# A change to a kernel

A Trainium2 kernel in raw Bass. Each change is traced through the code before it is run; then its result is given, and at the end why.

## The inputs

From the reference program:

~~~python
D_MODEL = 1024
BATCH = 1
SEQ = 1024
DEPTH = 1
DEC_BATCH = 1
DEC_SEQ = 512
PAST_LEN = 128
D_MIX = D_MODEL
HEAD_DIM = 64
CONV_W = 3 * D_MIX // 8
FOURIER_W = D_MIX // 4
SGU_W = D_MIX - CONV_W - FOURIER_W
CONV_HEADS = CONV_W // HEAD_DIM
FOURIER_GROUPS = FOURIER_W // HEAD_DIM
SGU_HEADS = SGU_W // HEAD_DIM
CONV_K = 3
CHUNK = 128
IN_W = 3 * CONV_W + FOURIER_W + 2 * SGU_W
SPLITS = (CONV_W, 2 * CONV_W, 3 * CONV_W, 3 * CONV_W + FOURIER_W, 3 * CONV_W + FOURIER_W + SGU_W)
N_EXPERTS = 16
CAPACITY_FACTOR = 2
D_EXPERT = D_MODEL
N_MOD = 6
EPS = 1e-6
kernel_name = 'hybrid_parallel_conv_fourier_sgu_ec_moe_encoder'
_drawn_inputs = setup_inputs
def setup_inputs(seed: int = 0) -> dict:
    key = jax.random.key(seed)
    ks = jax.random.split(key, 24)
    nrm = jax.random.normal
    f32 = jnp.float32
    return {
        'x_prompt': nrm(ks[0], (BATCH, SEQ, D_MODEL), f32),
        'x_sample': nrm(ks[1], (DEC_BATCH, DEC_SEQ, D_MODEL), f32),
        'c_prompt': nrm(ks[2], (BATCH, D_MODEL), f32),
        'c_sample': nrm(ks[3], (DEC_BATCH, D_MODEL), f32),
        'w_ada': nrm(ks[4], (DEPTH, D_MODEL, N_MOD * D_MODEL), f32) * (0.5 * D_MODEL ** -0.5),
        'b_ada': nrm(ks[5], (DEPTH, N_MOD * D_MODEL), f32) * 0.02,
        'g_mix': 1.0 + 0.02 * nrm(ks[6], (DEPTH, D_MODEL), f32),
        'w_in': nrm(ks[7], (DEPTH, D_MODEL, IN_W), f32) * D_MODEL ** -0.5,
        'conv_w': nrm(ks[8], (DEPTH, CONV_K, CONV_W), f32) * CONV_K ** -0.5,
        'g_sgu': 1.0 + 0.02 * nrm(ks[9], (DEPTH, SGU_W), f32),
        'w_spatial': nrm(ks[10], (DEPTH, SGU_HEADS, CHUNK, CHUNK), f32) * CHUNK ** -0.5,
        'b_spatial': 1.0 + 0.02 * nrm(ks[11], (DEPTH, SGU_HEADS, CHUNK), f32),
        'g_grp': 1.0 + 0.02 * nrm(ks[12], (DEPTH, D_MIX), f32),
        'w_out': nrm(ks[13], (DEPTH, D_MIX, D_MODEL), f32) * D_MIX ** -0.5,
        'g_ffn': 1.0 + 0.02 * nrm(ks[14], (DEPTH, D_MODEL), f32),
        'w_router': nrm(ks[15], (DEPTH, D_MODEL, N_EXPERTS), f32) * D_MODEL ** -0.5,
        'w_gate': nrm(ks[16], (DEPTH, N_EXPERTS, D_MODEL, D_EXPERT), f32) * D_MODEL ** -0.5,
        'w_up': nrm(ks[17], (DEPTH, N_EXPERTS, D_MODEL, D_EXPERT), f32) * D_MODEL ** -0.5,
        'w_down': nrm(ks[18], (DEPTH, N_EXPERTS, D_EXPERT, D_MODEL), f32) * D_EXPERT ** -0.5,
        'g_final': 1.0 + 0.02 * nrm(ks[19], (D_MODEL,), f32),
    }
def setup_inputs(seed=0):
    import zlib
    import numpy as np
    out = dict(_drawn_inputs(seed))
    spreads = {}
    factors = {'g_mix': 5.952,
     'g_sgu': 8.0,
     'b_spatial': 8.0,
     'g_grp': 8.0,
     'g_ffn': 8.0,
     'g_final': 2.829}
    for name, (base, spread) in spreads.items():
        noise = np.random.default_rng([zlib.crc32(name.encode()), seed]).standard_normal(out[name].shape)
        drawn = base * np.exp(spread * noise) if base else spread * noise
        out[name] = __import__('jax').numpy.asarray(drawn.astype(out[name].dtype))
    for name, factor in factors.items():
        out[name] = (out[name] * factor).astype(out[name].dtype)
    return out
~~~

## The kernel

This version passes the check below. Parts that the changes do not touch are left out, as marked.

~~~python
import itertools
import numpy as np
import concourse.bass as bass
from concourse import mybir
P = 128
D = 1024
KB = D // P
W = (1024, 512)
BASE = (0, W[0])
TOK = sum(W)
NT = TOK // P
GT = 4
# ... lines 13 to 16 left out
CONV_W, FOUR_W, SGU_W = 384, 256, 384
HD = 64
N_SGU = SGU_W // HD
COL = {"zb": 0, "zc": CONV_W, "za": 2 * CONV_W, "zf": 3 * CONV_W, "zu": 3 * CONV_W + FOUR_W,
# ... lines 21 to 24 left out
CAP = CAP_P + CAP_S
CAPS = (CAP_P, CAP_S)
AW = 256
N_ADA = 4
RS, SR = 3, 4
# ... lines 30 to 32 left out
SPL = 6
# ... lines 34 to 40 left out
V_C, V_GMIX, V_GGRP, V_CONV, V_GSGU, V_N = 0, 16, 24, 32, 41, 44
IDX_TILE = 2
HALF_AT = 32
NORMS = (2, 0, 1)
BLOCKS = (range(0, 3), range(3, 5), range(5, 8))
SPLIT_ORDER = [b for k in NORMS for b in BLOCKS[k]]
ROUTER = {2: (("tokens", 5), ("blocks", 6)), 3: (("logits", 6),), 4: (("tokens", 6), ("blocks", 7)), 5: (("logits", 7),),
          6: (("tokens", 7),)}
SOFTMAX_STEP, AFF_STEP = 6, 8
# ... lines 50 to 68 stand in the diff
    out = []
    for s in range(2):
        for kind, i in z_steps(s):
            if kind == "ada":
                out.append(("ada", i))
            elif kind in COL:
                out.append(("wi", s, kind, i))
                if s == 0 and (kind, i) in WO_AHEAD:
                    out.append(("wo", WO_AHEAD[kind, i]))
# ... lines 78 to 82 left out
def bank_events():
# ... lines 84 to 88 left out
    def job(*key):
        opened(*key)
        filled(*key)
# ... lines 92 to 103 left out
    for kind, i in FIRST:
# ... lines 105 to 107 left out
    for kind, i in FIRST:
        opened(kind, 0, i, 1)
    job("mod", 1)
    x_blocks(0, 0, 4, 8)
    x_blocks(0, 1, 4, 6)
    for kind, i in FIRST:
        filled(kind, 0, i, 0)
    x_blocks(0, 1, 6, 8)
    for kind, i in FIRST:
        filled(kind, 0, i, 1)
# ... lines 118 to 127 stand in the diff
                        job("ab", s, par, q)
            elif kind == "vt":
                for g in range(NG[s]):
                    job("vt", s, i, g)
            elif kind == "sv":
                for b in range(3):
                    for g in range(NG[s]):
                        job("sv", s, b, g)
            elif kind == "ssq":
                job("ssq", s, i)
# ... lines 138 to 216 left out
    home, before, user, now_open, left = {}, {}, {}, set(), {b: -1 for b in range(8)}
# ... lines 218 to 226 left out
        elif key in ADA_HALF:
# ... lines 228 to 257 left out
def encoder_kernel(nc, a, y_p, y_s):
    K = 1024
    base = (nc.sbuf_base + 63) // 64 * 64
    def at(name, offset, shape, dt=F32):
        return nc.alloc_sbuf_tensor_at(name, [P] + shape, dt, offset=base + int(offset))
    def pair(name, offsets, shape, dt=F32):
        return [at(f"{name}{s}", offsets[s] * K, shape(W[s]), dt) for s in range(2)]
    hT = pair("hT", (0, 32), lambda w: [2, KB, w], F32R)
# ... lines 266 to 272 stand in the diff
    wo = at("wo", 96 * K, [KB, 2, D], F32R)
    xg = pair("xg", (128, 0), lambda w: [w // GW, GT, D])
    ht_a = [[at(f"ht_a{s}{n}", o * K, [GW]) for n, o in enumerate(offs)] for s, offs in enumerate(((160, 162), (176, 178)))]
# ... lines 276 to 288 left out
    wraw = at("wraw", 184 * K, [RS, D])
# ... lines 290 to 326 left out
    def small(name, shape, dt=F32):
        t = at(name, top[0], shape, dt)
        n = 4
        for x in shape:
            n *= x
        top[0] += (n + 31) // 32 * 32
        return t
# ... lines 334 to 337 left out
    VT = small("VT", [V_N])
    silc = small("silc", [16])
    modT = small("modT", [2, 2, 4, 2])
    gsm = small("gsm", [2, 2, 2, 2])
    ssx = small("ssx", [NT])
    rsx = small("rsx", [NT])
    ssv = small("ssv", [NT])
    rsy = small("rsy", [NT, 3])
    ss2 = small("ss2", [NT])
    rs2 = small("rs2", [NT])
    ssf = small("ssf", [NT])
    rsf = small("rsf", [NT])
    sel = small("sel", [NE])
# ... lines 351 to 356 stand in the diff
    rowg = small("rowg", [2, NE], U32)
    halfrow = small("halfrow", [1])
    rowy = small("rowy", [1], U32)
    ssr = small("ssr", [2])
    gcur = small("gcur", [2])
    icur = small("icur", [2], U32)
    iscat = small("iscat", [2], U32)
    smax = small("smax", [TL[0], 1])
    ssh = small("ssh", [2])
    tick = small("tick", [2])
    assert base + top[0] <= nc.sbuf_usable_end, (base + top[0], nc.sbuf_usable_end)
    ps = nc.alloc_psum_tensor("ps", [P, 8, GW], F32)
# ... lines 369 to 373 left out
    def sems(*names):
        return [sem(n) for n in names]
# ... lines 376 to 379 left out
    home, before = bank_plan(events)
# ... lines 381 to 386 left out
    bank_filled = sem("bank_filled")
    drained = {"act": sem("bank_drained_by_act"), "dve": sem("bank_drained_by_dve"),
               "dve_sums": sem("bank_of_sums_drained"), "dve_mod": sem("bank_of_mod_drained")}
    def wait_filled(eng, *key):
        eng.wait_ge(bank_filled, index[key] + 1)
    def wait_drained(eng, *key):
        eng.wait_ge(drained[drainer[key]], nth[key])
    def bank(*key):
        return ps[:, home[key], :]
    def ada_bank(*key):
        return bank(*key)[:, AW * ADA_HALF[key]:AW * (ADA_HALF[key] + 1)]
# ... lines 398 to 402 left out
    raw_n = {c: n for n, c in enumerate(stream)}
    split_n = {c: n for n, c in enumerate(c for c in stream if c[0] in ("wi", "wo"))}
    ring = [c for c in stream if c[0] == "wi"]
    ring_n = {c: n for n, c in enumerate(ring)}
# ... lines 407 to 413 stand in the diff
    def wait_used(eng, c):
        wait_filled(eng, c[2], c[1], c[3], NG[c[1]] - 1)
    def split_may_go(c, ahead):
        if ahead[0] == "wo":
            return raw_n[ahead] <= raw_n[c] + 1
        early = ring_n[ahead] < ring_n[c] + SR and ahead[1] == c[1]
        return early and all(x[0] != "ada" for x in stream[raw_n[c]:raw_n[ahead] - RS + 1])
# ... lines 421 to 425 left out
            wait_filled(eng, "lg", *((s, t - 1) if t else (s - 1, TL[s - 1] - 1)))
    def wait_lgt_free(eng, s, t):
# ... lines 428 to 434 stand in the diff
    mod_out = [sem(f"mod_out{i}") for i in range(2)]
    xr_in = [sem(f"xr_in{i}") for i in range(2)]
# ... lines 437 to 439 left out
    xe_in, scattered, late_rounds = sems("xe_in", "scattered", "late_rounds")
    sp_tick, pool_tick = sems("sp_tick", "pool_tick")
    dve_step, act_step = sems("dve_step", "act_step")
    ones_set, silw_zero, silc_ready, silw_ready = sems("ones_set", "silw_zero", "silc_ready", "silw_ready")
    ssx_ready, var_x, std_x, xn_ready = sems("ssx_ready", "var_x", "std_x", "xn_ready")
    gsm_ready, ht_mod, hT_hi, hT_lo = sems("gsm_ready", "ht_mod", "hT_hi", "hT_lo")
    var_v, std_v, v_ready, conv_done = sems("var_v", "std_v", "v_ready", "conv_done")
    y_hi, y_lo, sq_done, sq_added, std_y, rsy_ready = sems("y_hi", "y_lo", "sq_done", "sq_added", "std_y", "rsy_ready")
    gsf_ready, x2_ready, ss2_ready, std_2, h2_ready, h2_first, x2_first, half_sum = sems(
        "gsf_ready", "x2_ready", "ss2_ready", "std_2", "h2_ready", "h2_first", "x2_first", "half_sum")
    sel_ready, wrt_in, exp_in, exp_out, aff_ready, topk_ready, routed = sems(
        "sel_ready", "wrt_in", "exp_in", "exp_out", "aff_ready", "topk_ready", "routed")
    w_hi, w_split = sems("w_hi", "w_split")
    t_filled, t_hi, t_lo = sems("t_filled", "t_hi", "t_lo")
    gu_filled, lo_copied, gu_summed = sems("gu_filled", "lo_copied", "gu_summed")
    silu_done, hid_done, hid_hi, hid_lo = sems("silu_done", "hid_done", "hid_hi", "hid_lo")
    d_used, ysl_copied, ye_sum, ye_ready, ye_free = sems("d_used", "ysl_copied", "ye_sum", "ye_ready", "ye_free")
    gate_cur, idx_cur, first_rows, prompt_in, prompt_hi, prompt_lo = sems(
        "gate_cur", "idx_cur", "first_rows", "prompt_in", "prompt_hi", "prompt_lo")
    ssf_ready, var_f, std_f, rsf_ready, fin_ready = sems("ssf_ready", "var_f", "std_f", "rsf_ready", "fin_ready")
    accg_in, rows_sum, ssr_ready, var_r, std_r, rows_ready, rows_out, root_set = sems(
# ... lines 461 to 486 left out
    with nc.Block() as block:
        @block.sync
        def _(sp):
# ... lines 490 to 495 left out
            def load_stream(n):
                c = stream[n]
                if n >= RS:
                    last = stream[n - RS]
# ... lines 500 to 509 stand in the diff
                if c[0] == "ada":
                    j, k = c[1] // KB, c[1] % KB
                    src = w_ada[P * k:P * (k + 1), D * (2 + j):D * (3 + j)]
                elif c[0] == "wi":
                    col = COL[c[2]] + P * c[3]
                    src = w_in[:, col:col + P].rearrange("(k p) n -> p k n", p=P)
                    slot = slot.rearrange("p (k n) -> p k n", k=KB)
                elif c[0] == "wo":
# ... lines 518 to 522 left out
                sp.dma_start(slot, src).then_inc(ws_in[n % RS], 16)
# ... lines 524 to 606 left out
        @block.gpsimd
        def _(pool):
            pool.memset(ones[:, :], 1.0).then_inc(ones_set, 1)
# ... lines 610 to 632 stand in the diff
                pool.tensor_copy(icur[:, :], rowg[:, :, bass.ds(e, 1)].rearrange("p a b -> p (a b)")
                                 ).then_inc(idx_cur, 1)
                pool.wait_ge(idx_cur, copies)
# ... lines 636 to 640 left out
            def scatter(e, copies):
# ... lines 642 to 646 left out
                pool.indirect_dma_start(acc_d, bass.IndirectOffsetOnAxis(ap=iscat[:, 0:1], axis=0), ye[:, 0, :],
                                        None, compute_op=ALU.add).then_inc(scattered, 16)
                pool.indirect_dma_start(acc_d, bass.IndirectOffsetOnAxis(ap=iscat[0:CAP_S, 1:2], axis=0),
                                        ye[0:CAP_S, 1, :], None, compute_op=ALU.add).then_inc(scattered, 16)
# ... lines 651 to 690 left out
        def _(act):
# ... lines 692 to 697 left out
            def drain(ins, *key):
                assert drainer[key] == "act"
                ins.then_inc(drained["act"], 1)
            def split_hi(c):
                n = raw_n[c]
                act.wait_ge(ws_in[n % RS], 16 * (n // RS + 1))
# ... lines 704 to 719 left out
                act.activation(dst, wraw[:, n % RS, :], ACT.Copy).then_inc(ws_hi, 1)
# ... lines 721 to 732 left out
            act.activation(silc[:, :], VT[:, V_C:V_C + 16], ACT.Silu).then_inc(silc_ready, 1)
            act.wait_ge(silc_ready, 1)
# ... lines 735 to 747 left out
            def hT_drains(s, g, pairs):
                act.wait_ge(gsm_ready, 2 if pairs.stop <= 2 else 4)
                cols = slice(GW * g, GW * (g + 1))
                for i in pairs:
# ... lines 752 to 756 left out
                    step(act.activation(tmp, bank("hT", s, g, 2 * i), ACT.Identity, bias=shift_of(s, 2 * i),
                                        scale=scale_of(s, 2 * i)))
                    after_step()
                    drain(act.activation(hT[s][:, 0, 2 * i, cols], tmp, ACT.Copy), "hT", s, g, 2 * i)
                    act.wait_ge(ht_mod, n + 1)
                    act.activation(hT[s][:, 0, 2 * i + 1, cols], ht_d[s][n % 2][:, :], ACT.Copy).then_inc(hT_hi, 1)
# ... lines 763 to 780 left out
            def mixers(s):
# ... lines 782 to 785 left out
                for g in range(NG[s]):
                    cols = slice(GW * g, GW * (g + 1))
                    for kind, i in FIRST:
                        wait_filled(act, kind, s, i, g)
                        drain(act.activation(zfT[s][:, i, cols], bank(kind, s, i, g), ACT.Copy), kind, s, i, g)
# ... lines 791 to 796 stand in the diff
                        act.activation(r, r, ACT.Sqrt).then_inc(std_v, 1)
                        if s:
                            for j in range(2, GT):
                                act.wait_ge(h2_out[j], 16 * TL[0] // GT)
                    for g in range(NG[s]):
                        cols = slice(GW * g, GW * (g + 1))
                        if kind == "zc":
# ... lines 804 to 806 left out
                            drain(act.activation(zca[s][:, cols], bank("zc", s, i, g), ACT.Copy), "zc", s, i, g)
                        if kind == "zu":
# ... lines 809 to 812 left out
                            drain(act.activation(Y[s][:, 5 + i, cols], bank("zu", s, i, g), ACT.Gelu_apprx_tanh),
                                  "zu", s, i, g)
                        if kind == "zv":
# ... lines 816 to 819 left out
                            drain(act.activation(vF[s][:, m % 2, :], bank("zv", s, i, g), ACT.Gelu_apprx_tanh),
                                  "zv", s, i, g)
                        if kind == "vt":
# ... lines 823 to 825 left out
                            drain(act.activation(v[s][:, GT * g:GT * (g + 1), P * i:P * (i + 1)],
                                                 bank("vt", s, i, g).rearrange("p (a n) -> p a n", a=GT), ACT.Copy),
                                  "vt", s, i, g)
                    if kind == "ab":
                        if s:
                            act.wait_ge(h2_ready, T0[1])
                        for par in range(2):
# ... lines 833 to 835 left out
                            drain(act.activation(out, bank("ab", s, par, 0), ACT.Copy), "ab", s, par, 0)
# ... lines 837 to 849 left out
            def y_split_hi(s, blocks):
                for b in blocks:
                    act.activation(Yhl[s][:, :, b, 0, :], Y[s][:, b, :].rearrange("p (g n) -> p g n", n=GW), ACT.Copy,
                                   scale=VT[:, V_GGRP + b:V_GGRP + b + 1]).then_inc(y_hi, 1)
            def mixers_end(s):
# ... lines 855 to 863 left out
                if s == 0:
                    for i in range(2):
                        act.wait_ge(mod_out[i], 32 * N_ADA // 2)
                for fb in range(2):
                    wait_filled(act, "even", s, fb)
                    drain(act.activation(Y[s][:, 3 + fb, half:2 * half].rearrange("p (k q) -> p q k", q=2),
# ... lines 870 to 879 left out
            def h2T_drain(s, t):
                for half in range(2):
# ... lines 882 to 885 left out
                    drain(act.activation(h2T[:, GT * half:GT * (half + 1), :].rearrange("p b n -> p (b n)"),
# ... lines 887 to 906 left out
            def residual(s):
                act.wait_ge(ones_set, 2)
                for t in range(TL[s]):
# ... lines 910 to 912 left out
                    for h in range(2) if tt < NT - 1 else ():
# ... lines 914 to 919 left out
                        drain(act.activation(x2[:, tt % 2, GW * h:GW * (h + 1)], bank("out", s, t, NORMS[0], h), ACT.Copy,
                                             scale=rsy[:, tt, NORMS[0]:NORMS[0] + 1]), "out", s, t, NORMS[0], h)
# ... lines 922 to 977 left out
            def tokens_hi(e):
                for k in range(4):
                    act.wait_ge(t_filled, e * 4 + (k + 1))
                    act.activation(xT[:, k:k + 5:4, 0:CAP],
                                   ps[:, k, 0:2 * CAP].rearrange("p (a n) -> p a n", a=2), ACT.Copy).then_inc(t_hi, 1)
            def hidden_hi(e, f):
                act.wait_ge(hid_done, e * FB + (f + 1))
                act.activation(hid[:, f, 0:CAP], hidf[:, f % 2, :], ACT.Copy).then_inc(hid_hi, 1)
# ... lines 986 to 996 left out
            def expert(e, last=False):
                for f in range(FB):
                    b = 2 * (f % 2)
                    act.wait_ge(gu_filled, e * FB + (f + 1))
                    act.activation(gu_l[:, f % 2, :, :], ps[:, b:b + 2, CAP:2 * CAP], ACT.Copy).then_inc(lo_copied, 1)
# ... lines 1002 to 1025 left out
                act.activation(ysl[0:CAP_S, :].rearrange("p (a n) -> p a n", a=2), ps[CAP_S:2 * CAP_S, 6:8, :],
                               ACT.Copy).then_inc(ysl_copied, 1)
# ... lines 1028 to 1046 left out
        def _(pe):
            order = [0]
            def open_bank(*key):
                assert events[order[0]] == ("open", key), (key, events[order[0]])
                order[0] += 1
                if before[key]:
                    wait_drained(pe, *before[key])
                return bank(*key)
            def fill(ins, *key):
                assert events[order[0]] == ("fill", key), (key, events[order[0]])
                order[0] += 1
                ins.then_inc(bank_filled, 1)
            def mm(out, lhsT, rhs, start, stop):
                return pe.matmul(out, lhsT, rhs, start=start, stop=stop, skip_group_check=True)
            def ada_mix(half):
                open_bank("adam", half)
                for k in range(KB):
                    pe.wait_ge(ada_in[KB * half + k], 16)
                    for j in range(4):
                        ins = mm(ada_bank("adam", half)[32 * j:32 * (j + 1), :], silw[:, k, :],
                                 ada_w[:, k // GT, half, k % GT, AW * j:AW * (j + 1)], k == 0, k == KB - 1)
                fill(ins, "adam", half)
            def mod_columns(half):
                open_bank("mod", half)
                wait_drained(pe, "adam", half)
                for m in range(2):
# ... lines 1073 to 1078 stand in the diff
                    open_bank("ada", n)
                at_n = raw_n["ada", c]
                pe.wait_ge(ws_in[at_n % RS], 16 * (at_n // RS + 1))
# ... lines 1082 to 1093 stand in the diff
                    out = open_bank("hT", s, g, b)
                    for t in range(GT):
                        tr = pe.transpose(out[:, P * t:P * (t + 1)], xg[s][:, g, t, P * b:P * (b + 1)], ident[:, :])
                    fill(tr, "hT", s, g, b)
# ... lines 1098 to 1101 left out
            def z_first(s, g, i):
# ... lines 1103 to 1106 left out
                for k in (2 * i, 2 * i + 1):
                    for kind, b in FIRST:
                        c = ("wi", s, kind, b)
                        if k == 0:
                            pe.wait_ge(ws_lo, split_n[c] + 1)
# ... lines 1112 to 1116 left out
            def w_in_block(s, kind, i):
                c = ("wi", s, kind, i)
                out = [open_bank(kind, s, i, g) for g in range(NG[s])]
                pe.wait_ge(ws_lo, split_n[c] + 1)
                for k in range(KB):
                    cols = slice(P * k, P * (k + 1))
                    for w, h in ((0, 0), (0, 1), (1, 0)):
                        for g in range(NG[s]):
                            last = k == KB - 1 and w == 1
                            ins = mm(out[g], slot_of(c)[:, w, cols], hT[s][:, h, k, GW * g:GW * (g + 1)],
                                     k == w == h == 0, last)
                            if last:
                                fill(ins, kind, s, i, g)
            def mixers(s):
                for i in range(KB // 2):
# ... lines 1132 to 1138 stand in the diff
                    elif kind == "vt":
                        for g in range(NG[s]):
                            wait_drained(pe, "zv", s, i, g)
                            out = open_bank("vt", s, i, g)
# ... lines 1143 to 1145 left out
                            fill(tr, "vt", s, i, g)
                    elif kind == "ab":
# ... lines 1148 to 1161 left out
            def head_dft(s):
                quarter, rows = W[s] // 4, W[s] // 8
                pe.wait_ge(folded, 8 * (s + 1))
# ... lines 1165 to 1203 left out
            def sequence_dft(s):
                quarter = W[s] // 4
                for par, name in enumerate(("even", "odd")):
# ... lines 1207 to 1210 left out
                    pe.wait_ge(ws_in[n % RS], 16 * (n // RS + 1))
# ... lines 1212 to 1223 left out
            def w_out_tile(s, t):
                tile = slice(P * (t % GT), P * (t % GT + 1))
                for k in NORMS:
# ... lines 1227 to 1229 left out
                    blocks = BLOCKS[k]
# ... lines 1231 to 1235 left out
                    for b in blocks:
                        for y, w in ((0, 0), (0, 1), (1, 0)):
                            for h in range(2):
                                last = b == blocks[-1] and y == 1
# ... lines 1240 to 1372 left out
            def product(out, slot, f):
                for k in range(KB):
# ... lines 1375 to 1378 left out
                    mm = pe.matmul(out[:, 0:2 * CAP], whi[:, slot, w], xT[:, k, :], start=k == 0, stop=k == KB - 1,
# ... lines 1380 to 1384 left out
            def down(e, k):
                for f in (2 * k, 2 * k + 1):
# ... lines 1387 to 1396 left out
                    for n in range(2):
                        w = slice(D * (f % 2) + GW * n, D * (f % 2) + GW * (n + 1))
                        pe.matmul(ps[:, 6 + n, :], both, whi[:, (8 + k) % SPL, w], start=start, stop=False)
                        mm = pe.matmul(ps[:, 6 + n, :], both, wlo[:, (8 + k) % SPL, w], start=False, stop=stop)
                mm.then_inc(d_used, 1)
# ... lines 1402 to 1429 left out
        def _(dve):
# ... lines 1431 to 1436 left out
            def drain(ins, *key):
                ins.then_inc(drained[drainer[key]], 1)
            def split_lo(c):
                dve.wait_ge(ws_hi, split_n[c] + 1)
                pair_of = wo[:, c[1], :, :] if c[0] == "wo" else slot_of(c)
                dve.tensor_tensor(pair_of[:, 1, :], wraw[:, raw_n[c] % RS, :], pair_of[:, 0, :].bitcast(F32),
                                  ALU.subtract).then_inc(ws_lo, 1)
# ... lines 1444 to 1452 left out
            step(dve.tensor_tensor(sel[:, :], ident[:, 0:NE], ident[:, 32:32 + NE], ALU.add))
            for j in (2, 3):
                after_step()
                ins = dve.tensor_tensor(sel[:, :], sel[:, :], ident[:, 32 * j:32 * j + NE], ALU.add)
                step(ins) if j < 3 else ins.then_inc(sel_ready, 1)
            wait_filled(dve, "vec")
            drain(dve.tensor_copy(VT[:, :], bank("vec")[:, 0:V_N]), "vec")
# ... lines 1460 to 1468 stand in the diff
                r = rsx[:, tt:tt + GT]
                dve.tensor_scalar(r, ssx[:, tt:tt + GT], 1.0 / D, EPS, ALU.mult, ALU.add).then_inc(var_x, 1)
# ... lines 1471 to 1473 left out
                for t in range(GT):
                    x = xg[s][:, g, t, :]
                    dve.tensor_scalar(x, x, rsx[:, tt + t:tt + t + 1], None, ALU.mult).then_inc(xn_ready, 1)
            def hT_drains(s, g, pairs):
                cols = slice(GW * g, GW * (g + 1))
                for i in pairs:
# ... lines 1480 to 1482 left out
                    dve.tensor_scalar(tmp, bank("hT", s, g, b), scale_of(s, b), shift_of(s, b),
                                      ALU.mult, ALU.add).then_inc(ht_mod, 1)
# ... lines 1485 to 1488 left out
                    drain(dve.tensor_tensor(hT[s][:, 1, b, cols], tmp, hT[s][:, 0, b, cols].bitcast(F32),
                                            ALU.subtract), "hT", s, g, b)
            def convolution(s, i):
# ... lines 1492 to 1498 left out
                dve.scalar_tensor_tensor(out=out[:, 0:w_ - 1], in0=a_[:, 1:w_], scalar=w[2], in1=out[:, 0:w_ - 1],
                                         op0=ALU.mult, op1=ALU.add).then_inc(conv_done, 1)
                dve.wait_ge(conv_done, 3 * s + i + 1)
            def v_sums(s):
# ... lines 1503 to 1510 left out
                dve.tensor_scalar(r, r, 1.0 / SGU_W, EPS, ALU.mult, ALU.add).then_inc(var_v, 1)
            def v_norm(s):
# ... lines 1513 to 1516 left out
                for t in range(TL[s]):
                    dve.tensor_scalar(v[s][:, t, :], v[s][:, t, :], r[:, t:t + 1], None, ALU.mult).then_inc(v_ready, 1)
            def fold(s):
# ... lines 1520 to 1528 left out
                for fb in range(2):
                    four = zfT[s][:, fb, :].rearrange("p (a n) -> p a n", a=4)
                    near, far = halves[s][:, fb, :, 1:quarter], halves[s][:, fb, :, half - 1:quarter:-1]
                    dve.tensor_tensor(four[:, 0:4:3, 1:quarter], near, far, ALU.add).then_inc(folded, 1)
                    dve.tensor_tensor(four[:, 1:3, 1:quarter], near, far, ALU.subtract).then_inc(folded, 1)
                ends = zfT[s][:, :, :].rearrange("p b (a n) -> p b a n", a=4)
                dve.tensor_copy(ends[:, :, 0:3:2, 0], halves[s][:, :, :, 0]).then_inc(folded, 1)
                dve.tensor_copy(ends[:, :, 3, 0], differences[:, :, quarter]).then_inc(folded, 1)
                dve.memset(ends[:, :, 1, 0], 0.0).then_inc(folded, 1)
                dve.tensor_copy(middle[:, :, 0], sums[:, :, quarter]).then_inc(folded, 1)
            def ab_drains(s):
                for par in range(2) if s == 0 else ():
                    wait_filled(dve, "ab", s, par, 1)
                    drain(dve.tensor_copy(AB[s][:, par, 1, :, :, :].rearrange("p a b c -> p (a b c)"),
                                          bank("ab", s, par, 1)), "ab", s, par, 1)
            def add_square(s, n):
# ... lines 1545 to 1548 left out
                dve.tensor_tensor(SQ[k][s][:, :], SQ[k][s][:, :], sqt[k][s][:, :], ALU.add).then_inc(sq_added, 1)
            def rs_var(s, k):
                tiles = slice(T0[s], T0[s] + TL[s])
                wait_filled(dve, "ssq", s, k)
                drain(dve.tensor_scalar(rsy[:, tiles, k], bank("ssq", s, k)[:, 0:TL[s]],
# ... lines 1554 to 1560 left out
            def mixers(s, between):
                if s:
                    for i in range(2):
                        dve.wait_ge(h2_out[i], 16 * TL[0] // GT)
                    wait_filled(dve, "h2T", 0, 5, 1)
# ... lines 1566 to 1573 stand in the diff
                        rs_var(s, 2)
                    if (kind, i) == ("zc", 2):
                        rs_inverse(s, 2)
                    for g in range(NG[s]):
                        cols = slice(GW * g, GW * (g + 1))
                        if kind == "za":
                            wait_filled(dve, "za", s, i, g)
                            wait_drained(dve, "zc", s, i, g)
# ... lines 1582 to 1587 stand in the diff
                    if (kind, i) == ("vt", 2):
                        if s:
# ... lines 1590 to 1607 left out
            def gating(s):
                dve.wait_ge(bsp_in, 16 * N_SGU)
                for i in range(3):
                    for g in range(NG[s]):
# ... lines 1612 to 1622 left out
                        drain(dve.tensor_tensor(Y[s][:, 5 + i, cols], Y[s][:, 5 + i, cols], svt[:, :], ALU.mult),
# ... lines 1624 to 1634 left out
            def mixers_end(s):
# ... lines 1636 to 1643 left out
                for fb in range(2):
# ... lines 1645 to 1650 left out
                    drain(dve.tensor_tensor(e, e, o, ALU.subtract), "odd", s, fb)
# ... lines 1652 to 1656 left out
            def h2T_drain(s, t):
# ... lines 1658 to 1661 left out
                drain(dve.tensor_copy(h2T[:, GT:KB, :].rearrange("p b n -> p (b n)"), bank("h2T", s, t, 1)),
                      "h2T", s, t, 1)
            def lt_drain(s, t):
                wait_filled(dve, "lt", s, t)
                drain(dve.tensor_copy(L[s][:, t, :], bank("lt", s, t)[:, 0:NE]), "lt", s, t)
            def last_tile():
# ... lines 1668 to 1673 left out
                for k in NORMS:
# ... lines 1675 to 1680 left out
                    for n, cols in enumerate(half):
                        wait_drained(dve, "out", s, t, k, n)
                        ins = dve.tensor_tensor(x[:, cols], x[:, cols], (xr[:, tt % 2, :] if k == NORMS[0] else h)[:, cols],
# ... lines 1684 to 1770 left out
            def aff_drains(s):
# ... lines 1772 to 1775 left out
                for g in range(NG[s]):
# ... lines 1777 to 1784 left out
                    drain(ins, "aff", s, g)
# ... lines 1786 to 1798 left out
            def topk_end(s):
# ... lines 1800 to 1813 left out
                ins = dve.tensor_tensor(i0, i0, where, ALU.add)
# ... lines 1815 to 1819 left out
            def chosen(s):
# ... lines 1821 to 1832 left out
                dve.tensor_scalar(rowid[0:cap, s, :], bank("idx", s)[0:cap, NE:2 * NE], float(BASE[s]), None, ALU.add
                                  ).then_inc(routed, 1)
                if s:
                    dve.tensor_scalar(rowg[:, 1, :], bank("idx", 1)[:, NE:2 * NE], 2.0, halfrow[:, 0:1], ALU.mult, ALU.add
# ... lines 1837 to 1840 left out
                    dve.tensor_copy(rowy[0:cap, :], bank("idx", 1)[0:cap, 2 * NE - 1:2 * NE]).then_inc(routed, 1)
                dve.wait_ge(routed, 7 if s else 3)
# ... lines 1843 to 1849 stand in the diff
                wait_filled(dve, "mod", half)
                drain(dve.tensor_copy(modT[:, half, :, :, :], ada_bank("mod", half).rearrange(
                    "p (m j n) -> p m j n", m=2, j=4)[:, :, :, 0:2]), "mod", half)
                wait_drained(dve, "mod", half)
                for s in range(2):
                    gmix = VT[:, V_GMIX + 4 * half:V_GMIX + 4 * half + 4].rearrange("p (c m) -> p m c", c=2)
                    dve.scalar_tensor_tensor(out=gsm[:, s, half, :, :], in0=modT[:, half, :, 2:4, s], scalar=1.0,
                                             in1=gmix, op0=ALU.add, op1=ALU.mult).then_inc(gsm_ready, 1)
# ... lines 1858 to 1860 left out
            for n, (h0, h1) in enumerate(((0, 4), (4, N_SGU))):
                wait_filled(dve, "wsp", n)
                drain(dve.tensor_copy(wspT[:, h0:h1, :].rearrange("p a n -> p (a n)"),
# ... lines 1864 to 1920 left out
            def outputs(e):
# ... lines 1922 to 1926 left out
                for n in range(2):
                    cols = slice(GW * n, GW * (n + 1))
                    dve.scalar_tensor_tensor(out=ye[:, 0, cols], in0=ps[:, 4 + n, :], scalar=gcur[:, 0:1],
                                             in1=gtf_b[:, 0, cols], op0=ALU.mult, op1=ALU.mult).then_inc(ye_ready, 1)
                dve.wait_ge(ysl_copied, e + 1)
                y = ye[0:CAP_S, 1, :]
                dve.tensor_tensor(y.rearrange("p (a n) -> p a n", a=2), ps[0:CAP_S, 6:8, :],
                                  ysl[0:CAP_S, :].rearrange("p (a n) -> p a n", a=2), ALU.add).then_inc(ye_sum, 1)
                dve.wait_ge(ye_sum, e + 2)
                dve.scalar_tensor_tensor(out=y, in0=y, scalar=gcur[0:CAP_S, 1:2], in1=gtf_b[0:CAP_S, 1, :],
                                         op0=ALU.mult, op1=ALU.mult).then_inc(ye_ready, 1)
# ... lines 1938 to 2036 left out
~~~

## The check

Each version is built for the chip and then run in the instruction-level simulator with its race detector on. The run must end, and the outputs must be finite and agree with the reference within bounds. A version can fail by a data race, a semaphore race, a deadlock, NaN or inf, wrong values, a read of memory that it has not written, or a refusal by the build. The simulator fills memory that was never written with NaN and refuses most reads of bytes that still belong to an earlier tile.

## Change 1, to the kernel above

~~~diff
--- before.py
+++ after.py
@@ -50,19 +50,25 @@
 ROUNDS = {9: 1, 10: 1, 11: 1, 12: 2, 14: 2, 15: 2, 16: 2, 17: 2, 19: 1, 20: 2}
 FIRST = (("zf", 0), ("zf", 1))
 AB_JOBS = (2, 1)
+N_SUMMED = (N_ADA - 1) * KB
 WO_AHEAD = {("zb", 0): 5, ("zb", 1): 6, ("zc", 2): 7, ("za", 2): 1, ("zb", 2): 2}
 def z_steps(s):
     order = ["zf0", "zf1", "zv0", "zv1", "ab0", "vt0", "zv2", "vt1", "zu0", "vt2", "zu1", "zu2", "zc0", "sv0", "za0", "zb0",
              "zc1", "za1", "ssq2", "zb1", "zc2", "za2", "zb2"]
-    out, blocks, ada = [], 0, 0
+    out, blocks, ada, due = [], 0, 0, {}
     for name in order:
         step = (name[:-1], int(name[-1]))
         out.append(step)
-        if step[0] in COL:
-            blocks += 1
-            for _ in range(2 if s == 0 and blocks >= len(FIRST) else 0):
-                out.append(("ada", ada))
-                ada += 1
+        if s or step[0] not in COL:
+            continue
+        blocks += 1
+        if blocks in due:
+            out.append(("sum", due[blocks]))
+        for _ in range(2 if blocks >= len(FIRST) else 0):
+            out.append(("ada", ada))
+            ada += 1
+            if ada % KB == 0 and ada <= N_SUMMED:
+                due[blocks + 1] = ada // KB - 1
     assert s or ada == N_ADA * KB
     return out
 def weight_stream():
@@ -118,10 +124,12 @@
     for s in range(2):
         for n, (kind, i) in enumerate(z_steps(s)):
             if kind == "ada":
-                if i % KB == 0:
+                if i == N_SUMMED:
                     opened("ada", i // KB)
-                if i % KB == KB - 1:
+                if i == N_ADA * KB - 1:
                     filled("ada", i // KB)
+            elif kind == "sum":
+                job("ada", i)
             elif kind == "ab":
                 for par in range(2):
                     for q in range(AB_JOBS[s]):
@@ -266,7 +274,9 @@
     Yhl = pair("Yhl", (0, 32), lambda w: [w // GW, KB, 2, GW], F32R)
     Y = pair("Y", (64, 64), lambda w: [KB, w])
     wring = pair("wring", (96, 0), lambda w: [SR, 2, D], F32R)
-    brow_r = at("brow_r", 76 * K, [N_ADA, AW])
+    brow_r = at("brow_r", 83 * K, [AW])
+    ada_sum = at("ada_sum", 72 * K, [2, D])
+    ada_part = at("ada_part", 68 * K, [D])
     brow_m = at("brow_m", 80 * K, [2, AW])
     stage_m = at("stage_m", 82 * K, [2, AW])
     stage_r = at("stage_r", 80 * K, [2, AW])
@@ -351,6 +361,7 @@
     chs = small("chs", [2, P])
     wspT = small("wspT", [N_SGU, P])
     middle = small("middle", [2, 32])
+    pick = small("pick", [2, 32])
     bsp = small("bsp", [3, P])
     gates = small("gates", [2, NE])
     rowid = small("rowid", [2, NE], U32)
@@ -407,7 +418,8 @@
     first_s = min(n for n, c in enumerate(ring) if c[1] == 1)
     splits = list(split_n)
     ws_in = [sem(f"ws_in{i}") for i in range(RS)]
-    ws_hi, ws_lo, ada_used, folded = sems("ws_hi", "ws_lo", "ada_used", "folded")
+    ws_hi, ws_lo, ada_used, folded, ada_dve, ada_act, ada_pool = sems(
+        "ws_hi", "ws_lo", "ada_used", "folded", "ada_dve", "ada_act", "ada_pool")
     def slot_of(c):
         n = ring_n[c]
         return wring[0][:, n % SR, :, :] if n < first_s else wring[1][:, (n - first_s + 2) % SR, :, :]
@@ -428,7 +440,7 @@
         if T0[s] + t:
             wait_filled(eng, "lt", *((s, t - 1) if t else (s - 1, TL[s - 1] - 1)))
     rows_in, small_in, wsp_in, bsp_in = sems("rows_in", "small_in", "wsp_in", "bsp_in")
-    brow_in, brow_zero = sems("brow_in", "brow_zero")
+    brow_in, brow_zero, brow_row, pick_ready = sems("brow_in", "brow_zero", "brow_row", "pick_ready")
     ada_in = [sem(f"ada_in{i}") for i in range(2 * KB)]
     x_in = [sem(f"x_in{i}") for i in range(3)]
     gtm_in, ffn_in, gtf_in = sems("gtm_in", "ffn_in", "gtf_in")
@@ -500,10 +512,13 @@
                     if last[0] == "dft":
                         wait_filled(sp, ("even", "odd")[last[2]], last[1], 1)
                     elif last[0] == "ada":
-                        if last[1] % KB == KB - 1:
+                        if last[1] < N_SUMMED:
+                            sp.wait_ge(ada_dve, last[1] + 1)
+                            sp.wait_ge(ada_act, last[1] + 1)
+                        elif last[1] % KB == KB - 1:
                             wait_filled(sp, "ada", last[1] // KB)
                         else:
-                            sp.wait_ge(ada_used, last[1] + 1 - last[1] // KB)
+                            sp.wait_ge(ada_used, last[1] + 1 - N_SUMMED)
                     else:
                         sp.wait_ge(ws_lo, split_n[last] + 1)
                 slot = wraw[:, n % RS, :]
@@ -610,23 +625,50 @@
             pool.memset(eps[:, :], EPS).then_inc(ones_set, 1)
             pool.memset(silw[:, :, :], 0.0).then_inc(silw_zero, 1)
             pool.memset(brow_m[:, :, :], 0.0).then_inc(brow_zero, 1)
-            pool.memset(brow_r[:, :, :], 0.0).then_inc(brow_zero, 1)
-            pool.wait_ge(brow_zero, 2)
+            pool.memset(pick[:, :, :], 0.0).then_inc(pick_ready, 1)
+            pool.wait_ge(pick_ready, 1)
+            for s in range(2):
+                pool.memset(pick[:, s, s:s + 1], 1.0).then_inc(pick_ready, 1)
+            pool.wait_ge(brow_zero, 1)
             for s in range(2):
                 for q in range(2):
                     pool.dma_start(brow_m[2 * 32 * q + s:2 * 32 * q + 64:32, :, :],
                                    a["b_ada"][0, D * q:D * (q + 1)].rearrange("(h c n) -> c h n", h=2, c=2)
                                    ).then_inc(brow_in, 16)
-                pool.dma_start(brow_r[s:P:32, :, :], a["b_ada"][0, 2 * D:6 * D].rearrange("(m j n) -> j m n", j=4, n=AW)
-                               ).then_inc(brow_in, 16)
             for h in range(N_SGU):
                 pool.dma_start(bsp[HD * (h % 2):HD * (h % 2) + HD, h // 2, :],
                                a["b_spatial"][0, h:h + 1, :].to_broadcast([HD, P])).then_inc(bsp_in, 16)
-            for j in range(N_ADA):
+            def bias_row(j):
+                for s in range(2):
+                    pool.dma_start(brow_r[s:P:32, :], a["b_ada"][0, D * (2 + j):D * (3 + j)].rearrange("(j n) -> j n", j=4)
+                                   ).then_inc(brow_row, 16)
+            def mod_rows(j):
                 wait_drained(pool, "ada", j)
                 for s in range(2):
                     pool.dma_start(mod_d[s, D * (2 + j):D * (3 + j)].rearrange("(j n) -> j n", j=4),
                                    stage_r[s:P:32, j % 2, :]).then_inc(mod_out[j % 2], 16)
+            wait_drained(pool, "mod", 1)
+            pool.memset(brow_r[:, :], 0.0).then_inc(brow_zero, 1)
+            pool.wait_ge(brow_zero, 2)
+            bias_row(0)
+            for c in range(N_SUMMED):
+                j, k = c // KB, c % KB
+                if j and k == 0:
+                    wait_filled(pool, "ada", j - 1)
+                pool.wait_ge(ada_act, c + 1)
+                if k == 0:
+                    ins = pool.tensor_copy(ada_sum[:, 1, :], ada_part[:, :])
+                else:
+                    pool.wait_ge(ada_pool, c)
+                    ins = pool.tensor_tensor(ada_sum[:, 1, :], ada_sum[:, 1, :], ada_part[:, :], ALU.add)
+                ins.then_inc(ada_pool, 1)
+                if j and k == 0:
+                    mod_rows(j - 1)
+                    bias_row(j)
+            for j in (N_ADA - 2, N_ADA - 1):
+                mod_rows(j)
+                if j < N_ADA - 1:
+                    bias_row(j + 1)
             wait_filled(pool, "ada", N_ADA - 1)
             pool.dma_start(silw[:, :, 0:NE], a["w_router"][0].rearrange("(k p) n -> p k n", p=P)).then_inc(wrt_in, 16)
             def gather(e, copies):
@@ -791,6 +833,13 @@
                 for n, (kind, i) in enumerate(z_steps(s)):
                     if kind in COL:
                         split_ahead(("wi", s, kind, i))
+                    if kind == "ada" and i < N_SUMMED:
+                        at_n = raw_n["ada", i]
+                        act.wait_ge(ws_in[at_n % RS], 16 * (at_n // RS + 1))
+                        if i:
+                            act.wait_ge(ada_pool, i)
+                        act.activation(ada_part[:, :], wraw[:, at_n % RS, :], ACT.Copy,
+                                       scale=silc[:, KB + i % KB:KB + i % KB + 1]).then_inc(ada_act, 1)
                     if (kind, i) == ("zc", 0):
                         act.wait_ge(var_v, s + 1)
                         r = ssv[:, T0[s]:T0[s] + TL[s]]
@@ -1073,6 +1122,16 @@
                     tr = pe.transpose(ada_bank("mod", half)[:, P * m:P * (m + 1)], stage_m[:, half, P * m:P * (m + 1)],
                                       ident[:, :])
                 fill(tr, "mod", half)
+            def ada_sums(n):
+                open_bank("ada", n)
+                pe.wait_ge(ada_dve, KB * (n + 1))
+                pe.wait_ge(ada_pool, KB * (n + 1))
+                pe.wait_ge(pick_ready, 3)
+                for s in range(2):
+                    for j in range(4):
+                        ins = mm(ada_bank("ada", n)[32 * j:32 * (j + 1), :], pick[:, s, :],
+                                 ada_sum[:, s, AW * j:AW * (j + 1)], s == 0, s == 1)
+                fill(ins, "ada", n)
             def ada(c):
                 n, k = c // KB, c % KB
                 if k == 0:
@@ -1082,12 +1141,10 @@
                 for j in range(4):
                     ins = mm(ada_bank("ada", n)[32 * j:32 * (j + 1), :], silw[:, k, :],
                              wraw[:, at_n % RS, AW * j:AW * (j + 1)], k == 0, k == KB - 1)
-                    if j < 3:
-                        continue
-                    if k < KB - 1:
-                        ins.then_inc(ada_used, 1)
-                    else:
-                        fill(ins, "ada", n)
+                if k < KB - 1:
+                    ins.then_inc(ada_used, 1)
+                else:
+                    fill(ins, "ada", n)
             def x_blocks(s, g, first, end):
                 pe.wait_ge(xn_ready, T0[s] + GT * (g + 1))
                 for b in range(first, end):
@@ -1132,7 +1189,10 @@
                     wait_pair(s, NG[s] - 1, i)
                 for n, (kind, i) in enumerate(z_steps(s)):
                     if kind == "ada":
-                        ada(i)
+                        if i >= N_SUMMED:
+                            ada(i)
+                    elif kind == "sum":
+                        ada_sums(i)
                     elif kind in COL:
                         if (kind, i) not in FIRST:
                             w_in_block(s, kind, i)
@@ -1460,9 +1520,23 @@
             def ada_drain(n):
                 cols = stage_r[:, n % 2, :]
                 wait_filled(dve, "ada", n)
+                dve.wait_ge(brow_row, 32 * (n + 1))
                 if n >= 2:
                     dve.wait_ge(mod_out[n % 2], 32)
-                drain(dve.tensor_tensor(cols, ada_bank("ada", n), brow_r[:, n, :], ALU.add), "ada", n)
+                drain(dve.tensor_tensor(cols, ada_bank("ada", n), brow_r[:, :], ALU.add), "ada", n)
+            def ada_prompt(c):
+                j, k = c // KB, c % KB
+                acc, chunk = ada_sum[:, 0, :], wraw[:, raw_n["ada", c] % RS, :]
+                dve.wait_ge(ws_in[raw_n["ada", c] % RS], 16 * (raw_n["ada", c] // RS + 1))
+                if k == 0:
+                    if j:
+                        wait_filled(dve, "ada", j - 1)
+                    ins = dve.tensor_scalar(acc, chunk, silc[:, k:k + 1], None, ALU.mult)
+                else:
+                    dve.wait_ge(ada_dve, c)
+                    ins = dve.scalar_tensor_tensor(out=acc, in0=chunk, scalar=silc[:, k:k + 1], in1=acc, op0=ALU.mult,
+                                                   op1=ALU.add)
+                ins.then_inc(ada_dve, 1)
             def x_norm(s, g):
                 tt = T0[s] + GT * g
                 dve.wait_ge(ssx_ready, tt + GT)
@@ -1566,8 +1640,14 @@
                 for n, (kind, i) in enumerate(z_steps(s)):
                     if kind in COL:
                         split_ahead(("wi", s, kind, i))
-                    if kind == "ada" and i % KB == KB - 1:
-                        ada_drain(i // KB)
+                    if kind == "ada" and i == 0:
+                        dve.wait_ge(silc_ready, 1)
+                    if kind == "ada" and i < N_SUMMED:
+                        ada_prompt(i)
+                    if kind == "sum":
+                        ada_drain(i)
+                    if kind == "ada" and i == N_ADA * KB - 1:
+                        ada_drain(N_ADA - 1)
                     if (kind, i) == ("zc", 0):
                         v_norm(s)
                     if (kind, i) == ("zb", 1):
@@ -1582,6 +1662,8 @@
                             drain(dve.tensor_tensor(zca[s][:, cols], bank("za", s, i, g), zca[s][:, cols], ALU.mult),
                                   "za", s, i, g)
                         if kind == "zb":
+                            if s == 0 and i == 1:
+                                dve.wait_ge(ada_pool, N_SUMMED)
                             wait_filled(dve, "zb", s, i, g)
                             drain(dve.tensor_tensor(Y[s][:, i, cols], bank("zb", s, i, g), cv[s][:, cols], ALU.mult),
                                   "zb", s, i, g)
@@ -1843,7 +1925,7 @@
                 drain(dve.memset(tick[:, 0:1], 0.0), "idx", s)
                 wait_drained(dve, "idx", s)
             def mod_drain(half):
-                dve.wait_ge(brow_in, 16 * 6)
+                dve.wait_ge(brow_in, 16 * 4)
                 wait_filled(dve, "adam", half)
                 drain(dve.tensor_tensor(stage_m[:, half, :], ada_bank("adam", half), brow_m[:, half, :], ALU.add),
                       "adam", half)
~~~

### Trace

1. Hunks in order.
- `N_SUMMED` = 3·8 = 24.
- `z_steps` adds `("sum", j)` steps for s = 0.
- `bank_events`: bank "ada" 0..2 becomes one job at the sum; "ada" 3 opens at chunk 24 and fills at 31.
- SBUF: `brow_r` shrinks to [AW] at 83K; new `ada_sum` at 72K ([2, D] fp32, 72–80K) and `ada_part` at 68K (68–72K).
- New small `pick` [2, 32].
- New semaphores `ada_dve`, `ada_act`, `ada_pool`, `brow_row`, `pick_ready`.
- SP: slot-reuse waits for ada chunks.
- Pool: `pick` memsets, `bias_row`, `mod_rows`, accumulation into `ada_sum[:, 1]`.
- Act: scaled copy into `ada_part`.
- PE: `ada_sums`; `ada` only for chunks ≥ 24.
- DVE: `ada_drain` waits `brow_row`; `ada_prompt` accumulates `ada_sum[:, 0]`; a wait before zb1; `brow_in` count 96 → 64.

2. Step order, s = 0. There are 17 COL blocks; blocks 2..17 emit two chunks each, 32 in all. Block b emits chunks 2(b−2) and 2(b−2)+1. `ada` reaches 8 at block 5 (zv2), so sum0 follows block 6 (zu0), ahead of chunks 8, 9. It reaches 16 at block 9 (zc0), so sum1 follows block 10 (za0). It reaches 24 at block 13 (za1), so sum2 follows block 14 (zb1), ahead of chunks 24, 25. Block 11 is zb0 with chunks 18, 19.

3. Aliases with `Y[0]` at 64K, [KB, 1024] fp32, 4 KiB a block: block 1 is 68–72K (`ada_part`), blocks 2, 3 are 72–80K (`ada_sum`), block 4 is 80–84K (`brow_m`, `stage_m`, `stage_r`, `brow_r`).
- Can zb1's write of `Y[0][:, 1]` overtake uses of `ada_part`? DVE waits `ada_pool ≥ 24`, which follows Pool's last read; Pool had waited `ada_act ≥ 24`. Chunk 23 is issued before zb1, so the wait is reachable.
- zb2 writes block 2, read by PE in sum2. DVE passed `wait_filled(dve, "ada", 2)` in `ada_drain(2)` earlier. The skill's TensorE page states matmuls complete in program order, so the fill covers all eight reads.
- Blocks 3 and 4 are written by Act in `mixers_end` after `mod_out[i] ≥ 64`, which follows drains 0..3 and hence every read of `ada_sum`, `brow_r` and `stage_r`. The last `bias_row` precedes drain 3 through `brow_row ≥ 128`.
- An earlier tenant of 68–80K would be in allocation lines that are left out; none is printed.

4. New `brow_r` at 83–84K lies on `stage_m[:, 1, :]` (82K + 1 KiB). Pool's memset follows `wait_drained(pool, "mod", 1)`; that drain follows the fill of PE's transposes, which read `stage_m`, and those waited for the "adam" drain that wrote it. `stage_r` spans 80–82K over `brow_m`, whose reads DVE itself waited out through the "mod" fill. `brow_in`: four DMAs remain, 64 matches.

5. `brow_r` cycle. Memset, `brow_zero ≥ 2`, `bias_row(0)` gives `brow_row` 32. `ada_drain(n)` waits 32(n+1). Is `bias_row(j)` in flight before drain j−1 has read? `mod_rows(j - 1)` opens with `wait_drained(pool, "ada", j-1)`, and that drain passed its `brow_row` wait, so only one pair of DMAs is outstanding and each wait is a full count. The tail runs `mod_rows(2)`, `bias_row(3)`, `mod_rows(3)`. `mod_out[0]` gets 32 at j = 0 and 32 at j = 2; `ada_drain(2)` waits 32 before `mod_rows(2)` can issue.

6. Sample chain. Act chunk i waits `ws_in`, then `ada_pool ≥ i`, so Pool's read of chunk i−1 is complete. Pool chunk c waits `ada_act ≥ c+1`, and `ada_pool ≥ c` for k > 0. At k = 0 with j > 0 it waits the fill of sum j−1, which waited `ada_pool ≥ 8j`. Could chunk 8 deadlock? Act chunk 8 needs `ada_pool ≥ 8` only; Pool chunk 8 needs sum0, which needs `ada_dve ≥ 8` and `ada_pool ≥ 8`, both from chunks issued before zu0. Pool then blocks in `mod_rows(0)` on DVE's `ada_drain(0)`, which needs the fill and `brow_row ≥ 32`, both already available. Act's read of `silc` follows its own `wait_ge(silc_ready, 1)`.

7. Prompt chain. DVE chunk c waits `ws_in`, then `ada_dve ≥ c` for k > 0, or the fill of sum j−1 at k = 0; chunk 0 waits `silc_ready`. PE's `ada_dve ≥ 8(n+1)` cannot be passed over: for n = 0 and 1 chunk 8(n+1) waits for the fill, and for n = 2 the count ends at 24. Operands are SBUF fp32 starting at partition 0. The sample scale uses column `KB + k`, the prompt column k, consistent with 16 columns for two vectors; the lines that build `silw` from `silc` are left out.

8. Slot reuse and the stream. SP waits both `ada_dve` and `ada_act ≥ c+1` for c < 24, the two readers of the slot. For c = 24..30, `ada_used` counts 1..7 and the wait is c+1−24; c = 31 waits the fill. Can `split_ahead` block DVE or Act before they free an ada slot? `split_may_go` admits a wi split only if no ada lies in `stream[raw_n[c]:raw_n[ahead] - RS + 1]`. At zv0 (index 4, then a2, a3, zv1 at 7) the slice is [zv0], so zv1's load needs only zv0's split, and chunk 1, which both engines have handled. A wo split at `raw_n[c] + 1` needs the ada chunk at `raw_n[c]` − 2, issued in the previous block. Act's chunk 17 needs Pool past `mod_rows(1)`, hence `ada_drain(1)`, which DVE reaches after its za0 drain and before its chunks 16, 17. No cycle appears in the printed lines; the body of `split_ahead` is left out.

9. `ada_sums`. `pick[:, s, s]` = 1 on every partition, written after `pick_ready ≥ 1`; PE waits 3, the total. For quadrant j, s = 0 starts and writes row 0 as the partition sum, other rows zero; s = 1 adds row 1. Each start clears the written-bits only on its own quadrant, per the skill's PSUM page, and all four starts precede the adds in different quadrants. The same page warns that a start clears the whole bank's bits there: the other half of an `ADA_HALF` bank loses bits, not data, and the eight matmuls are consecutive. Rows 32j+s match `stage_r[s:P:32]` and `brow_r[s:P:32]`. Both operands are fp32 on 128 partitions, output 256 columns. Drain order on DVE (after zu0, za0, zb1's position, chunk 31) against `nth`: DVE at the sum step drains directly after the block's own drains, matching the event order; `bank_plan` is left out.

10. Removed: the early memset and loads of `brow_r`, replaced in steps 4 and 5; PE's `ws_in` waits for chunks 0..23, which PE no longer reads. `pick` adds 256 bytes against a total that cannot be formed.

11. Weighing. No printed line leaves a race, an ambiguous wait or a cycle. The riskiest new access is DVE's zb1 write into `Y[0][:, 1]` over `ada_part`, closed by `dve.wait_ge(ada_pool, N_SUMMED)`; next is the memset of `brow_r` over `stage_m`, closed by `wait_drained(pool, "mod", 1)`. Residual risk lies in unprinted allocations in 68–80K and the bank plan. The forecast is a pass.

Verdict before the run: it passes the check (chance of passing: 66 in 100).

### Result

The version passed the check. It also gave the right result on a Trainium2 chip.

## Why change 1 passed

A near version failed with a data race:

~~~text
RaceCondition: Single-core race (core 0)
WRITE(Y0_53) without proper synchronization with prior op READ(ada_part_59) which is Pool instruction #57, but this WRITE is only synchronized with Pool instructions through #56.
Prior Instruction I-737 :  PL TensorTensor wait:S[ada_pool]>=23 out=[dt.float32@ada_sum_58_set+1024:[[2048, 128], [1, 1024]]] in=[dt.float32@ada_sum_58_set+1024:[[2048, 128], [1, 1024]], dt.float32@ada_part_59_set:[[1024, 128], [1, 1024]]] op=AluOpType.add  update:S[ada_pool]++1
[cut]
~~~

From that version to this one:

~~~diff
--- before.py
+++ after.py
@@ -63,4 +63,6 @@
             continue
         blocks += 1
+        if blocks in due:
+            out.append(("sum", due[blocks]))
         for _ in range(2 if blocks >= len(FIRST) else 0):
             out.append(("ada", ada))
@@ -68,6 +70,4 @@
             if ada % KB == 0 and ada <= N_SUMMED:
                 due[blocks + 1] = ada // KB - 1
-        if blocks in due:
-            out.append(("sum", due[blocks]))
     assert s or ada == N_ADA * KB
     return out
@@ -1663,4 +1663,6 @@
                                   "za", s, i, g)
                         if kind == "zb":
+                            if s == 0 and i == 1:
+                                dve.wait_ge(ada_pool, N_SUMMED)
                             wait_filled(dve, "zb", s, i, g)
                             drain(dve.tensor_tensor(Y[s][:, i, cols], bank("zb", s, i, g), cv[s][:, cols], ALU.mult),
~~~

The tightest place is the alias of `ada_part` (68–72K) with block 1 of `Y[0]`: `Y[0]` starts at 64K and a block is 1024 fp32, 4 KiB. The rule comes from the code: DVE's write `Y[s][:, i, cols]` at zb1 must follow Pool's last read of `ada_part`, the add of chunk 23. `dve.wait_ge(ada_pool, N_SUMMED)` gives that order: the 24th increment hangs on that add, and Pool had waited `ada_act` ≥ 24, so Act's last write is covered too. Chunks 22 and 23 are issued after za1, ahead of zb1, so the wait can be met.

The near version lacks this line. Its other difference puts each `("sum", j)` step after the block's two ada chunks instead of before them; sum 2 follows zb1 in both orders, so that hunk does not touch this race. Its message names a write of `Y0_53` against I-737, the Pool add with `wait:S[ada_pool]>=23`, which is chunk 23. The writer is cut from the message; the zb1 drain is the only printed write to block 1 of `Y[0]`. It was synchronized through #56, one short of #57. That fits Act's chunk 23, which waits only `ada_pool` ≥ 23; DVE likely inherits this through later cross-engine waits. `ada_drain(2)`, which would cover 24 through PE's `ada_pool` wait, comes after zb1's drains on DVE.

In the earlier code nothing but `Y` is printed at 68–72K; the old `brow_r` lay at 76–80K. What the near version does on a chip: not run.

The trace in hindsight. Step 3 decided it: it placed `ada_part` on block 1 of `Y[0]` and named `dve.wait_ge(ada_pool, N_SUMMED)`, the line whose absence gave the near version's race.

Step 8 is right that a wo split "needs the ada chunk at `raw_n[c]` − 2". At zb0 the stream runs za0, ada 16, ada 17, zb0, wo; `raw_n[c]` − 2 is chunk 16, issued after za0, while the step then argues chunk 17. The false part is that Act's chunk 17 "needs Pool past `mod_rows(1)`". It waits `ada_pool` ≥ 17, which Pool's copy of chunk 16 gives, and that copy is issued before `mod_rows(1)`. Chunk 18 is the first that needs Pool past it. No cycle follows, as `ada_drain(1)` comes ahead of all these chunks on DVE.

Steps 3, 7, 8 and 9 rested on left-out lines (allocations, `silw`, `split_ahead`, `bank_plan`). The pass and the chip result settle these, and the space for `pick`.

To carry over. When a new scratch buffer is placed by offset over a tensor written later, find the first writer of each overlapped block on each engine and check that a wait, its own or through other engines' waits, or an explicit drain puts it behind the scratch buffer's last access on each engine. A wait inherited from the producer of a single-slot chain covers one read too few.
